# A change to a kernel

A Trainium2 kernel in Tile. Each change is traced through the code before it is run; then its result is given, and at the end why.

## The inputs

From the reference program:

~~~python
D_MODEL = 1024
BATCH = 1
SEQ = 512
DEPTH = 1
HEAD_DIM = 64
A_HEADS = 8
A_KV_HEADS = 2
A_WINDOW = 128
B_HEADS = 8
B_KV_GROUPS = 2
CMP_BLOCK = 32
CMP_STRIDE = 16
CMP_HIDDEN = 256
SLC_BLOCK = 64
SLC_TOPK = 16
NSA_WINDOW = 512
NUM_BUCKETS = 32
MAX_DISTANCE = 128
D_FF = 2816
CONV_WIDTH = 3
Q_BLOCK = 128
EPS = 1e-6
NEG = -1e30
BIG = 1e30
A_Q_DIM = A_HEADS * HEAD_DIM
A_KV_DIM = A_KV_HEADS * HEAD_DIM
B_Q_DIM = B_HEADS * HEAD_DIM
B_KV_DIM = B_KV_GROUPS * HEAD_DIM
B_GATE_DIM = 3 * B_HEADS
IN_SPLITS = (A_Q_DIM, A_KV_DIM, A_KV_DIM, B_Q_DIM, B_KV_DIM, B_KV_DIM, B_KV_DIM, B_KV_DIM, B_KV_DIM, B_KV_DIM, B_GATE_DIM, D_MODEL, D_MODEL)
IN_DIM = sum(IN_SPLITS)
IN_OFFSETS = tuple(int(o) for o in np.cumsum(IN_SPLITS)[:-1])
kernel_name = 'hybrid_swa_nsa_convffn'
_drawn_inputs = setup_inputs
def setup_inputs(seed: int = 0) -> dict:
    key = jax.random.key(seed)
    ks = jax.random.split(key, 20)
    f32 = jnp.float32
    def nrm(k, shape, scale):
        return jax.random.normal(k, shape, f32) * scale
    L, D = DEPTH, D_MODEL
    cmp_in = CMP_BLOCK * HEAD_DIM
    return {
        'x': nrm(ks[0], (BATCH, SEQ, D), 1.0),
        'norm_mix': 1.0 + nrm(ks[1], (L, D), 0.02),
        'w_in': nrm(ks[2], (L, D, IN_DIM), D ** -0.5),
        'attn_sinks': nrm(ks[3], (L, A_HEADS), 0.5),
        'cmp_pos_k': nrm(ks[4], (L, CMP_BLOCK, HEAD_DIM), 0.1),
        'cmp_w1_k': nrm(ks[5], (L, cmp_in, CMP_HIDDEN), cmp_in ** -0.5),
        'cmp_w2_k': nrm(ks[6], (L, CMP_HIDDEN, HEAD_DIM), CMP_HIDDEN ** -0.5),
        'cmp_pos_v': nrm(ks[7], (L, CMP_BLOCK, HEAD_DIM), 0.1),
        'cmp_w1_v': nrm(ks[8], (L, cmp_in, CMP_HIDDEN), cmp_in ** -0.5),
        'cmp_w2_v': nrm(ks[9], (L, CMP_HIDDEN, HEAD_DIM), CMP_HIDDEN ** -0.5),
        'w_up_a': nrm(ks[10], (L, A_Q_DIM, D), A_Q_DIM ** -0.5),
        'w_up_b': nrm(ks[11], (L, B_Q_DIM, D), B_Q_DIM ** -0.5),
        'w_out': nrm(ks[12], (L, D, D), D ** -0.5),
        'norm_ffn': 1.0 + nrm(ks[13], (L, D), 0.02),
        'w_ffn_in': nrm(ks[14], (L, D, 2 * D_FF), D ** -0.5),
        'conv_w': nrm(ks[15], (L, CONV_WIDTH, 2 * D_FF), CONV_WIDTH ** -0.5),
        'conv_b': nrm(ks[16], (L, 2 * D_FF), 0.01),
        'w_ffn_out': nrm(ks[17], (L, D_FF, D), D_FF ** -0.5),
        'rel_bias_table': nrm(ks[18], (NUM_BUCKETS, A_HEADS + B_HEADS), 0.5),
        'norm_final': 1.0 + nrm(ks[19], (D,), 0.02),
    }
def setup_inputs(seed=0):
    import zlib
    import numpy as np
    out = dict(_drawn_inputs(seed))
    spreads = {}
    factors = {'norm_mix': 8.0,
     'attn_sinks': 51.86,
     'cmp_pos_k': 8.0,
     'cmp_pos_v': 10.525,
     'norm_ffn': 3.65,
     'conv_b': 7.658,
     'norm_final': 8.065}
    for name, (base, spread) in spreads.items():
        noise = np.random.default_rng([zlib.crc32(name.encode()), seed]).standard_normal(out[name].shape)
        drawn = base * np.exp(spread * noise) if base else spread * noise
        out[name] = __import__('jax').numpy.asarray(drawn.astype(out[name].dtype))
    for name, factor in factors.items():
        out[name] = (out[name] * factor).astype(out[name].dtype)
    return out
~~~

## The kernel

This version passes the check below. Parts that the changes do not touch are left out, as marked.

~~~python
import numpy as np
import concourse.bass as bass
import concourse.tile as tile
from concourse import mybir
from concourse.masks import make_identity
F32 = mybir.dt.float32
F32R = mybir.dt.float32r
AF = mybir.ActivationFunctionType
ALU = mybir.AluOpType
PSUM = bass.MemoryType.PSUM
P = 128
S = 512
D = 1024
NT = 4
KD = D // P
FF = 2816
NF = FF // P
EPS = 1e-6
HUGE = 3.0e38
COPIES = 32
AORD = 'ka qa0 qa1 kc qa2 h00 qa3 h01 vc h02 ksl h10 qb0 h11 h03 h12 qb1 h13 kw'
GORD = 'ga0 ga1 ga2 ga3 qb2 ga4 qb3 ga5 ga6 ga7 gb6 gb4 gb5 gb7 gb1 gb2 gb3 gb0 u0 u1 u2 u3'
POOLJ = set('ga0 ga1 ga2 ga3 ga4 ga5 ga6 ga7 gb0 gb1 gb2 gb3 gb4 gb6 gb7 h00 h02 h10 h12 h13 ka kc ksl qa2 qa3 qb0 qb1 qb2'.split())
U1J = (0, 1, 2)
WOP = (3, 4, 5, 6, 7)
RATIO = (1.6, 0.34, 1.5, 1.69)
HPJ = 24
BORD = ((3, 2, 1, 0), (1, 3, 2, 0))
FIRST = '''
# ... lines 30 to 35 left out
NPA, NPB = (1, 2, 3), (2, 3)
BANKS = dict(mm=2, sc=2, pt=3, o=1)
SPLIT, CUT = 3, 256
RAW = 3
BLK = {}
for _n, _c in [("kc", 1280), ("vc", 1408), ("ka", 512), ("qa0", 0), ("qa1", 128), ("qa2", 256), ("qa3", 384),
               ("ksl", 1536), ("kw", 1792), ("qb0", 768), ("qb1", 896), ("qb2", 1024), ("qb3", 1152)]:
    BLK[_n] = (len(BLK), _c)
for _i in range(8):
    BLK[f"ga{_i}"] = (len(BLK), 2072 + 128 * _i)
for _i in range(8):
    BLK[f"gb{_i}"] = (len(BLK), 3096 + 128 * _i)
NV = 408
ZW = 640
ZA = 384
def hybrid(tc, x, wv, wblk, w1, w2, wua, wub, wout, wfi, wfo, nmix, nffn, nfin, sinks, par, table, onehot, out):
    nc = tc.nc
    V, A, G = nc.vector, nc.scalar, nc.gpsimd
    T = nc.tensor
    def bc(ap, n):
        return bass.AP(tensor=ap.tensor, offset=ap.offset, ap=[[0, P], [1, n]])
    import contextlib
    es = contextlib.ExitStack()
    with es:
        C = es.enter_context(tc.tile_pool(name="const", bufs=1))
        SM = es.enter_context(tc.tile_pool(name="small", bufs=4))
        SL = es.enter_context(tc.tile_pool(name="slots", bufs=1))
        WR = es.enter_context(tc.tile_pool(name="wring", bufs=3))
        ea = contextlib.ExitStack()
        AT = ea.enter_context(tc.tile_pool(name="attn", bufs=2))
        PS = es.enter_context(tc.tile_pool(name="psum", bufs=2, space=PSUM))
        DR = es.enter_context(tc.tile_pool(name="scratch", bufs=1, space=bass.MemoryType.DRAM))
        def slot(i, shape, dt, name):
            return SL.tile(shape, dt, tag=f"s{i}", name=name)
        def bank(tag, name):
            return PS.tile([P, 512], F32, tag=tag, name=name, bufs=BANKS[tag])
        f = lambda t: t.bitcast(F32)
        def split(hi, lo, src, eng=None):
            A.copy(hi, src)
            step = 256 if eng is G else 1 << 20
            n = hi.shape[-1]
            for c in range(0, n, step):
                sl = (slice(None),) * (len(hi.shape) - 1) + (slice(c, min(c + step, n)),)
                (eng or V).tensor_tensor(lo[sl], src[sl], f(hi)[sl], op=ALU.subtract)
        def weight(src, name, eng=None):
            raw = WR.tile([P, 1024], F32, tag="raw", name=f"raw_{name}", bufs=RAW)
            nc.sync.dma_start(raw, src)
            hl = WR.tile([P, 2, 1024], F32R, tag="hl", name=f"hl_{name}", bufs=3)
            split(hl[:, 0], hl[:, 1], raw, eng)
            return hl
        def three(ps, wh, wl, xh, xl, start, stop):
            T.matmul(ps, wh, xh, start=start, stop=False)
            T.matmul(ps, wh, xl, start=False, stop=False)
            T.matmul(ps, wl, xh, start=False, stop=stop)
        x01 = slot(4, [P, 2, D], F32, "x01")
        x23 = slot(5, [P, 2, D], F32, "x23")
        xt = [(x01, x23)[t // 2][:, t % 2] for t in range(NT)]
        halves = [slice(0, 512), slice(512, 1024)]
        gx = slot(6, [33, D + 256 + 16], F32, "gx")
        grow, tab = gx[:1, :D], gx[:, D + 256 :]
        tabc = gx[:, D : D + 256].rearrange("p (b c h) -> p b c h", b=2, h=8)
        gr = slot(14, [1, 2, D], F32R, "gr")
        og = slot(15, [P, 2, ZA + ZW], F32, "og")
        oh, gsb = og[:33, 0], og[:, 1]
        nsink = SM.tile([P, 8], F32, tag="n8", name="nsink", bufs=1)
        wvr = [slot(7 + h, [P, 4, NV], F32, f"wvr{h}") for h in range(2)]
        wvh = [slot(9 + h, [P, 4, NV], F32R, f"wvh{h}") for h in range(2)]
        wvl = [slot(11 + h, [P, 4, NV], F32R, f"wvl{h}") for h in range(2)]
        warm = C.tile([P, 2], F32, name="warm")
        mhalf = warm[:, 1:2]
        ident = C.tile([P, P], F32, name="ident")
        prm = C.tile([P, par.shape[1]], F32, name="prm")
        cw = lambda tap, blk: prm[:, tap * 44 + blk : tap * 44 + blk + 1]
        cb = lambda blk: prm[:, 132 + blk : 133 + blk]
        pos = [prm[:, 176:192], prm[:, 192:208]]
        valid0 = prm[:, 208:209]
        def rstd_of(ssq, name):
            r = SM.tile([P, 1], F32, tag="rstd", bufs=3, name=f"rstd_{name}")
            V.tensor_scalar(r, ssq, 1.0 / D, EPS, op0=ALU.mult, op1=ALU.add)
            G.tensor_tensor(r, r, mhalf, op=ALU.pow)
            return r
        def transposed(h, dsth, dstl, t, kh, name):
            pt = bank("pt", f"tp_{name}_{t}_{kh}")
            for k in range(4):
                T.transpose(pt[:, k * P : (k + 1) * P], h[:, (4 * kh + k) * P : (4 * kh + k + 1) * P], ident)
            pv = pt.rearrange("p (k q) -> p k q", k=4)
            split(dsth[kh][:, :, t * P : (t + 1) * P], dstl[kh][:, :, t * P : (t + 1) * P], pv)
# ... lines 123 to 126 left out
        VB = slot(13, [P, NT, 4, P], F32R, "VB")
        gate = C.tile([P, NT, 3, 8], F32, name="gate")
        VA = slot(16, [P, NT, 2, P], F32R, "VA")
        one = VA.rearrange("p t n d -> p (t n d)")[:, :512]
        junk = WR.tile([P, D], F32, tag="raw", name="junk", bufs=RAW)
        first = FIRST.split()
        st, ps_v, tp_x, out_v = {}, {}, {}, {}
        pgs = ((0, ZA, 0), (ZA, ZA + 512, 1), (ZA + 512, ZA + ZW, 1))
        def wv_of(w, h, c):
            return w[h][:, 2 * c : 2 * c + 2]
        def busy(n):
            for i in range(n):
                T.matmul(bank("mm", "idle"), one[:, :P], one, start=True, stop=True)
        def out_of(t):
            if t not in out_v:
                ps = ps_v[t][:, 0:384].rearrange("p (n d) -> p n d", d=64)
                out_v[t] = ps[:, 0:2], ps[:, 2:6], SM.tile([P, 24], F32, tag="eg", name=f"eg{t}", bufs=2)
            return out_v[t]
        def do(u):
# ... lines 146 to 156 left out
            elif what in ("sq", "sqa", "sqb"):
                t = n[0]
                if t not in st:
                    st[t] = [SM.tile([P, c], F32, tag=g, bufs=3, name=f"{g}x_{t}") for g, c in (("s2", 2), ("ssq", 1), ("rstd", 1))]
# ... lines 161 to 212 left out
            elif what == "pg":
                V.tensor_copy(tabc, tab.rearrange("p (b h) -> p b h", b=2)[:, :, None].to_broadcast([33, 2, 16, 8]))
                for i, (c0, c1, b) in enumerate(pgs):
                    pgs_t.append(bank("pt", f"pg{c0}"))
                    T.matmul(pgs_t[i][:, : c1 - c0], tabc[:, b].rearrange("p c h -> p (c h)"), oh[:, c0:c1], start=True, stop=True)
            elif what == "pgc":
                for i, (c0, c1, b) in enumerate(pgs):
                    A.copy(gsb[:, c0:c1], pgs_t[i][:, : c1 - c0])
            else:
                raise ValueError(u)
        xlast, pgs_t = [None, None], []
        with tc.manual_schedule():
            V.memset(f(one), 1.0)
            V.memset(warm[:, 0:1], 0.0)
            V.memset(mhalf, -0.5)
            make_identity(nc, ident)
            G.memset(tab, 1.0)
            nc.scalar.dma_start(grow, nmix)
            A.activation(warm[:, 0:1], warm[:, 0:1], AF.Exp)
            for h in range(2):
                nc.sync.dma_start(xt[0][:, halves[h]], x[0:P, halves[h]])
            for h in range(2):
                for c in range(2):
                    nc.sync.dma_start(wv_of(wvr, h, c), wv[h][:, 2 * c : 2 * c + 2])
                if h == 0:
                    nc.sync.dma_start(xt[1], x[P : 2 * P])
            for t in range(2, NT):
                nc.sync.dma_start(xt[t], x[t * P : (t + 1) * P])
            nc.sync.dma_start(tab[:32], table)
            nc.sync.dma_start(oh, onehot)
            nc.sync.dma_start(prm, par)
            nc.sync.dma_start(nsink, bc(sinks, 8))
            gam = [bank("sc", f"gam{h}") for h in range(2)]
            for u in first:
                do(u)
        jobs, done = [], set()
        def proj_job(name, evac, tag="mm"):
            def run(hl):
                ps = bank(tag, f"p_{name}")
                for k in range(KD):
                    sl = slice(k * P, (k + 1) * P)
                    three(ps, hl[:, 0, sl], hl[:, 1, sl], xh(k), xl(k), k == 0, k == KD - 1)
                    yield 0.64
                evac(ps)
            jobs.append((name, lambda: weight(wblk[BLK[name][0]], name, G if name in POOLJ else None), run))
        def hp(on=True):
            return tc.high_priority() if on else contextlib.nullcontext()
        def filler():
            with tc.issue_after(xlast[0].ins), tc.issue_after(xlast[1].ins):
                i, nxt = 0, jobs[0][1]()
            while nxt is not None:
                name, _, run = jobs[i]
                cur, nxt, i = nxt, None, i + 1
                if i < len(jobs):
                    with hp(i >= HPJ), tc.issue_after(xlast[0].ins), tc.issue_after(xlast[1].ins):
                        nxt = jobs[i][1]()
                yield from run(cur)
                done.add(name)
                yield 0.0
        budget = [0.0]
        fl = []
        def fill(us):
            budget[0] += us
            while budget[0] > 0 and fl:
                try:
                    budget[0] -= next(fl[0])
                except StopIteration:
                    fl.clear()
        def need(*names):
            while not done.issuperset(names):
                next(fl[0])
        cx = slot(14, [P, 2016], F32, "cx")
        X = cx[:, :992].rearrange("p (s c) -> p s c", s=16)
        acc1 = [cx[:, 992 + 256 * i : 1248 + 256 * i] for i in range(2)]
        w2r = cx[:, 1504:].rearrange("p (i k c d) -> p i k c d", i=2, k=2, c=2)
        VC = C.tile([32, 2, P], F32R, name="VC")
        VZ = C.tile([P, 4, P], F32R, name="VZ")
        G.memset(f(VZ), 0.0)
        NC = 31
        XX = {}
        def blocks_of(i):
            def evac(ps):
                XX[i] = slot((11, 8)[i], [P, 16, P], F32R, f"XX{i}")
                for c in (62, 126):
                    G.memset(f(XX[i])[:, :, c : c + 2], 0.0)
                for g in range(2):
                    src = ps[64 * g : 64 * g + 64].rearrange("p (c s) -> p s c", s=16)
                    for lp in range(2):
                        for jh in range(2):
                            V.tensor_tensor(
                                X[64 * lp : 64 * lp + 64, 8 * jh : 8 * jh + 8, 31 * g : 31 * g + 31],
                                src[:, lp::2, jh : jh + NC],
                                pos[i][64 * lp : 64 * lp + 64, 8 * jh : 8 * jh + 8, None].to_broadcast([64, 8, NC]),
                                op=ALU.add,
                            )
                split(XX[i][:, :, 0:62], XX[i][:, :, 64:126], X)
            return evac
        def h1_job(i, b):
            def run(hl):
                hl = hl.rearrange("p l (j n) -> p l j n", j=4)
                ph = bank("mm", f"h1_{i}{b}")
                for jj in range(4):
                    for l in range(2):
                        T.matmul(ph[:, :256], XX[i][:, 4 * b + jj], hl[:, l, jj], start=(jj == 0 and l == 0), stop=(jj == 3 and l == 1))
                yield 0.86
                ac = acc1[i]
                if b == 0:
                    A.copy(ac, ph[:, :256])
                else:
                    V.tensor_tensor(ac, ac, ph[:, :256], op=ALU.add)
                if b < 3:
                    return
                hb = AT.tile([62, 256], F32, tag="P", name=f"hb{i}", bufs=8)
                hp = AT.tile([62, 256], F32, tag="P", name=f"hp{i}", bufs=8)
                u = AT.tile([62, 256], F32, tag="P", name=f"u{i}", bufs=8)
                A.copy(hb, ac[64:126])
                V.tensor_tensor(hp, ac[0:62], hb, op=ALU.add)
                A.activation(u, hp, AF.Square)
                V.tensor_scalar(u, u, 0.044715, 1.0, op0=ALU.mult, op1=ALU.add)
                V.tensor_tensor(u, u, hp, op=ALU.mult)
                A.activation(hb, u, AF.Tanh, scale=0.7978845608028654)
                V.scalar_tensor_tensor(hb, hb, 1.0, hp, op0=ALU.add, op1=ALU.mult)
                pt = bank("sc", f"hT{i}")
                for k in range(2):
                    T.transpose(pt[:, 64 * k : 64 * k + 62], hb[:, k * P : (k + 1) * P], ident[:62, :62])
                hT = AT.tile([P, 2, 62], F32, tag="P", name=f"hT_{i}", bufs=8)
                A.mul(hT, pt[:, :128].rearrange("p (k c) -> p k c", k=2)[:, :, :62], 0.5)
                pk = bank("sc", f"cmp_{i}")
                if i == 0:
                    for k in range(2):
                        T.matmul(pk[:, :62], w2r[:, 0, k].rearrange("p c d -> p (c d)"), hT[:, k], start=(k == 0), stop=(k == 1))
                    pv = pk[:, :62].rearrange("p (g c) -> p g c", g=2)
                    ks = KS()
                    G.memset(f(ks)[:, :, :, NC:32], 0.0)
                    split(ks[:, :, 0, :NC], ks[:, :, 1, :NC], pv)
                else:
                    for g in range(2):
                        for k in range(2):
                            T.matmul(pk[:NC, 64 * g : 64 * g + 64], hT[:, k, 31 * g : 31 * g + 31], w2r[:, 1, k, 0], start=(k == 0), stop=(k == 1))
                    pv = pk[:NC, :128].rearrange("p (g d) -> p g d", g=2)
                    split(VC[:NC, :, 0:64], VC[:NC, :, 64:128], pv)
            jobs.append((f"h1_{i}{b}", lambda: weight(w1[i, b], f"w1_{i}_{b}", G if f"h{i}{b}" in POOLJ else None), run))
        def keys(tile_, c0=0):
            def evac(ps):
                for g in range(2):
                    src = ps[64 * g : 64 * g + 64]
                    if c0 is None:
                        src = src.rearrange("p (b k) -> p b k", b=NT)
                        hi, lo = tile_()[:, g, 0, :, 2:], tile_()[:, g, 1, :, 2:]
                    else:
                        hi, lo = tile_()[:, g, 0, c0 : c0 + S], tile_()[:, g, 1, c0 : c0 + S]
                    A.copy(hi[0:64], src)
                    A.copy(hi[64:128], src)
                    V.tensor_tensor(lo[0:64], src, f(hi)[0:64], op=ALU.subtract)
                    V.tensor_tensor(lo[64:128], src, f(hi)[0:64], op=ALU.subtract)
            return evac
        def queries(tile_, r0):
            def evac(ps):
                for c in range(2):
                    a, b = slice(64 * c, 64 * c + 64), slice(64 - 64 * c, 128 - 64 * c)
                    hi = tile_()[a, r0 + c]
                    A.mul(hi, ps[a], -0.125)
                    V.scalar_tensor_tensor(tile_()[b, r0 + c], ps[a], -0.125, f(hi), op0=ALU.mult, op1=ALU.subtract)
            return evac
        made = {}
        def lazy(name, i, shape, dt=F32R):
            def get():
                if name not in made:
                    made[name] = slot(i, shape, dt, name)
                return made[name]
            return get
        def ka():
            if "KA" not in made:
                made["KA"] = slot(6, [P, 2112], F32R, "KA")[:, :2080].rearrange("p (g l b k) -> p g l b k", g=2, l=2, b=NT)
                G.memset(f(made["KA"])[:, :, :, :, 0:2], 0.0)
            return made["KA"]
        KA = ka
        KS = lazy("KS", 7, [P, 2, 2, 32 + S])
        KW = lazy("KW", 8, [P, 2, 2, S])
        QA = [lazy(f"QA{g}", 4 + g, [P, 4, S]) for g in range(2)]
        QB = [lazy(f"QB{g}", (9, 6)[g], [P, 4, S]) for g in range(2)]
        YA = [lazy(f"YA{g}", (12, 15)[g], [P, 2, 2, S]) for g in range(2)]
        YB = [lazy(f"YB{g}", (14, 9)[g], [P, 2, 2, S]) for g in range(2)]
        GA = [lazy(f"GA{h}", 4 + h, [P, 4, S], F32) for h in range(2)]
        GB = [lazy(f"GB{h}", (11, 16)[h], [P, 4, S], F32) for h in range(2)]
        def gates(Gt, m):
            return lambda ps: A.copy(Gt[m // 4]()[:, m % 4], ps)
        evacs = dict(kc=blocks_of(0), vc=blocks_of(1), ka=keys(KA, None), ksl=keys(KS, 32), kw=keys(KW),
                     qa0=queries(QA[0], 0), qa1=queries(QA[0], 2), qa2=queries(QA[1], 0), qa3=queries(QA[1], 2),
                     qb0=queries(QB[0], 0), qb1=queries(QB[0], 2))
        for nm in AORD.split():
            if nm[0] == "h":
                h1_job(int(nm[1]), int(nm[2]))
            else:
                proj_job(nm, evacs[nm])
        sig, last_exp, last_y = [None], [None], [None]
        def gates_a():
            if not sig[0]:
                need(*(f"ga{m}" for m in range(8)))
                with tc.issue_after(last_exp[0].ins):
                    for h in range(2):
                        sig[0] = A.activation(GA[h](), GA[h](), AF.Sigmoid)
        def exp(*a, **k):
            with tc.issue_after(sig[0].ins) if sig[0] else contextlib.nullcontext():
                last_exp[0] = A.activation(a[0], a[1], AF.Exp, **k)
        def up_job(mp):
            def run(hl):
                gates_a()
                for mm in range(2):
                    m = 2 * mp + mm
                    ps = bank("mm", f"up0_{m}")
                    for k in range(4):
                        sl = slice((mm * 4 + k) * P, (mm * 4 + k + 1) * P)
                        y = YA[k // 2]()[:, k % 2]
                        three(ps, hl[:, 0, sl], hl[:, 1, sl], y[:, 0], y[:, 1], k == 0, k == 3)
                        yield 0.64
                    gt = GA[m // 4]()[:, m % 4]
                    V.tensor_tensor(gt, gt, ps, op=ALU.mult)
            jobs.append((f"u{mp}", lambda: weight(wua[mp], f"up0_{mp}", G), run))
        for nm in GORD.split():
            if nm[0] == "u":
                up_job(int(nm[1]))
            elif nm[0] == "q":
                proj_job(nm, queries(QB[1], 2 * (int(nm[2]) - 2)))
            else:
                proj_job(nm, gates(GA if nm[1] == "a" else GB, int(nm[2])))
        fl.append(filler())
        need(AORD.split()[0])
        for i in range(2):
            for c in range(2):
                nc.sync.dma_start(w2r[:, i, :, c], w2[i].rearrange("(k p) d -> p k d", p=P))
        gdr = DR.tile([COPIES, 8, ZA + ZW], F32, name="gdr")
        rows = gdr.rearrange("(u c) h z -> u (c h) z", u=2)
        for u in range(2):
            nc.sync.dma_start(rows[u], gsb)
        gd = gdr[:, :, :]
        def toeplitz(dst, h0, nh, col, n):
            w = ZA + ZW
            for p0 in range(0, P, COPIES):
                nc.sync.dma_start(
                    dst[p0 : p0 + COPIES],
                    bass.AP(tensor=gd.tensor, offset=gd.offset + h0 * w + col + 127 - p0,
                            ap=[[8 * w - 1, COPIES], [w, nh], [1, n]]),
                )
        TA = slot(10, [P, 2112], F32, "TA")[:, :2064].rearrange("p (h y) -> p h y", h=8)
        V.tensor_scalar(TA[:, :, P], nsink, -1.0, None, op0=ALU.mult)
        V.memset(TA[:, :, P + 1], 1e30)
        toeplitz(TA[:, :, :P], 0, 8, 0, P)
        toeplitz(TA[:, :, P + 2 :], 0, 8, P, P)
        def scores(ptile, Q, r, b, Kt, g, c0, n, Tt, h, y0, nm, cmp=None):
            ps = bank("sc", "scores")
            q = Q[:, r, b * P : (b + 1) * P]
            lo = 32 if cmp else 0
            T.matmul(ps[:, : lo + n], q, Kt[:, g, 0, c0 - lo : c0 + n], start=True, stop=False)
            T.matmul(ps[:, : lo + n], q, Kt[:, g, 1, c0 - lo : c0 + n], start=False, stop=True)
            if cmp:
                cmp(ps)
                ps = ps[:, lo:]
            V.tensor_tensor_reduce(ptile[:, :n], ps[:, :n], Tt[:, h, y0 : y0 + n], 1.0, HUGE, ALU.add, ALU.min, nm)
            return 2 * max(0.107, n * 0.00042)
        def probs_T(srcs, n, kslice):
            pt = bank("pt", "pT")
            for r in range(4):
                T.transpose(pt[:n, r * P : (r + 1) * P], srcs[r][:, kslice], ident)
            ph = AT.tile([P, 512], F32R, tag="pth", name="pth")
            pl = AT.tile([P, 512], F32R, tag="ptl", name="ptl")
            split(ph[:n], pl[:n], pt[:n])
            return ph, pl
        def o_out(po, dst, b):
            tmp = AT.tile([64, 512], F32, tag="otmp", name="otmp", bufs=1)
            A.copy(tmp, po[64:128])
            y = AT.tile([P, 2, P], F32, tag="oy", name="oy")
            t4 = tmp.rearrange("p (a c q) -> p a c q", a=2, c=2)
            p4 = po[0:64].rearrange("p (a c q) -> p a c q", a=2, c=2)
            for c in range(2):
                V.tensor_tensor(y[64 * c : 64 * c + 64], p4[:, :, c], t4[:, :, c], op=ALU.add)
            sl = slice(b * P, (b + 1) * P)
            last_y[0] = A.copy(dst[:, :, 0, sl], y)
            V.tensor_tensor(dst[:, :, 1, sl], y, f(dst[:, :, 0, sl]), op=ALU.subtract)
        def unit_a(b, g):
# ... lines 493 to 495 left out
            def s1():
                nm = SM.tile([P, 4], F32, tag="nma", name="nma", bufs=2)
                sm = SM.tile([P, 4], F32, tag="sma", name="sma", bufs=2)
                pr = []
                for r in range(4):
                    p = AT.tile([P, 512], F32, tag="P", name="Pa", bufs=8)
# ... lines 502 to 531 left out
        def unit_b(b, g, br, st):
# ... lines 533 to 535 left out
            def s1():
                Q, Tt = QB[g](), TB[g]
                nm = SM.tile([P, 4], F32, tag="nmb", name="nmb", bufs=2)
                sm = SM.tile([P, 4], F32, tag="smb", name="smb", bufs=2)
# ... lines 540 to 542 left out
                if br == 1:
                    nc_, sc_ = (SM.tile([P, 4], F32, tag=t_, name=t_, bufs=2) for t_ in ("nmc", "smc"))
                    pcs = mine["pcs"] = AT.tile([P, 4, 32], F32, tag="pcs", name="pcs")
                    pv = pcs[:, :, :ncmp]
                    G.memset(pcs[:, :, ncmp:], 0.0)
                def cmp_max(r, src):
                    V.tensor_tensor_reduce(pcs[:, r, :ncmp], src, Tt[:, r, ys], 1.0, HUGE, ALU.add, ALU.min, nc_[:, r : r + 1])
                def cmp_soft():
                    V.tensor_tensor(pv, pv, nc_[:, :, None].to_broadcast([P, 4, ncmp]), op=ALU.subtract)
                    exp(pv, pv, scale=-1.0)
                    V.tensor_reduce(sc_, pv, axis=mybir.AxisListType.X, op=ALU.add)
                    V.reciprocal(sc_, sc_)
                    V.tensor_tensor(sc_, sc_, gate[:, b, 0, 4 * g : 4 * g + 4], op=ALU.mult)
                    V.tensor_tensor(pv, pv, sc_[:, :, None].to_broadcast([P, 4, ncmp]), op=ALU.mult)
# ... lines 557 to 567 left out
                for r in range(4):
                    p = AT.tile([P, 512], F32, tag="P", name="Pb", bufs=8)
# ... lines 570 to 580 left out
            def cmp_T():
                pt = bank("pt", "pcT")
                T.transpose(pt[:, :P], mine["pcs"].rearrange("p r c -> p (r c)"), ident)
                ph = AT.tile([P, 512], F32R, tag="pth", name="pch")
                pl = AT.tile([P, 512], F32R, tag="ptl", name="pcl")
                split(ph[:, :P], pl[:, :P], pt[:, :P])
                return ph[:, :P], pl[:, :P]
            def s2():
# ... lines 589 to 603 left out
                for i in range(len(todo) + 1):
# ... lines 605 to 613 left out
                    prev = cur
                    yield 0.86
                if br == 2:
                    o_out(po, YB[g](), b)
                yield 0.0
            return s1, s2
        pend = [None]
        def step(gen, ratio):
            if gen is None:
                return False
            try:
                fill(next(gen) * RATIO[ratio])
                return True
            except StopIteration:
                return False
        def run_unit(unit, ratio):
            g1 = unit[0]() if unit else None
            g2 = pend[0][1]() if pend[0] else None
            while True:
                a = step(g1, ratio)
                b = step(g2, ratio)
                if not (a or b):
                    break
            pend[0] = unit
        need("ka", "qa0", "qa1")
        for b in range(NT):
            run_unit(unit_a(b, 0), 0)
        need("qa2", "qa3")
        for b in range(NT):
            run_unit(unit_a(b, 1), 1)
        TB = []
        for g in range(2):
            TB.append(slot((11, 10)[g], [P, 4, 512], F32, f"TB{g}"))
            toeplitz(TB[g], 4 * g, 4, ZA, 512)
            if g:
                gates_a()
            need(*(("ksl", "qb0", "qb1", "kw", "h1_03", "h1_13"), ("qb2", "qb3"))[g])
            for r in range(4):
                A.copy(VZ[32 * r : 32 * r + NC, r], f(VC)[:NC, g])
            for b in BORD[g]:
# ... lines 654 to 656 left out
        run_unit(None, 3)
        if fl:
            need(*GORD.split())
        GA, GB = [t() for t in GA], [t() for t in GB]
        YA, YB = [t() for t in YA], [t() for t in YB]
        ea.close()
        AT = es.enter_context(tc.tile_pool(name="ffn", bufs=2))
        tags = [t_ for i in range(4) for t_ in ("mm", "pt", "sc", "o") if BANKS[t_] > i]
        cyc = [0]
        def dense(name):
            cyc[0] += 1
            return bank(tags[cyc[0] % 8], name)
        with tc.issue_after(last_y[0].ins):
            for m in range(8):
                A.activation(GB[m // 4][:, m % 4], GB[m // 4][:, m % 4], AF.Sigmoid)
        MH = [slot(7 + h, [P, 4, S], F32R, f"MH{h}") for h in range(2)]
        ML = [slot((13, 6)[h], [P, 4, S], F32R, f"ML{h}") for h in range(2)]
        for mp in range(4):
            hl = weight(wub[mp], f"up1_{mp}", G if mp in U1J else None)
            for mm in range(2):
                m = 2 * mp + mm
                ps = dense(f"up1_{m}")
                for k in range(4):
                    sl = slice((mm * 4 + k) * P, (mm * 4 + k + 1) * P)
                    y = YB[k // 2][:, k % 2]
                    three(ps, hl[:, 0, sl], hl[:, 1, sl], y[:, 0], y[:, 1], k == 0, k == 3)
                gt = GB[m // 4][:, m % 4]
                V.tensor_tensor(gt, gt, ps, op=ALU.mult)
                V.tensor_tensor(gt, gt, GA[m // 4][:, m % 4], op=ALU.add)
                split(MH[m // 4][:, m % 4], ML[m // 4][:, m % 4], gt)
        NS = slot(12, [P, D], F32, "nffn")
        nc.sync.dma_start(NS, bc(nffn, D))
        X1 = [slot((14, 15)[h], [P, 2, D], F32, f"X1_{h}") for h in range(2)]
        x1 = [X1[t // 2][:, t % 2] for t in range(NT)]
        for t in range(NT):
            nc.sync.dma_start(x1[t], x[t * P : (t + 1) * P])
        hls = []
        for k in range(KD):
            weng = G if k in WOP else None
            if k < 3:
                hl = weight(wout[k], f"wout{k}", weng)
            else:
                raw = WR.tile([P, 1024], F32, tag="raw", name=f"raw_wo{k}", bufs=RAW)
                nc.sync.dma_start(raw, wout[k])
                hl = slot((10, 0, 1, 2, 3)[k - 3], [P, 2, 1024], F32R, f"hl_wo{k}")
                split(hl[:, 0], hl[:, 1], raw, weng)
            hls.append(hl)
        hTh = [slot(4 + h, [P, 4, S], F32R, f"hTh{h}") for h in range(2)]
        hTl = [slot((9, 16)[h], [P, 4, S], F32R, f"hTl{h}") for h in range(2)]
        for t in range(NT):
            acc = [bank(("mm", "sc", "o", "mm", "sc")[(2 * t + h) % 5], f"wo{t}{h}") for h in range(2)]
            for h in range(2):
                for k in range(KD):
# ... lines 710 to 712 left out
            s2 = SM.tile([P, 2], F32, tag="s2", bufs=3, name=f"s2_{t}")
            for h in range(2):
                sl = slice(h * 512, (h + 1) * 512)
                V.tensor_tensor(x1[t][:, sl], x1[t][:, sl], acc[h], op=ALU.add)
                junk = AT.tile([P, D], F32, tag="junk", name=f"junk2{t}{h}", bufs=1)
                A.activation(junk[:, :512], x1[t][:, sl], AF.Square, accum_out=s2[:, h : h + 1])
            ssq = SM.tile([P, 1], F32, tag="ssq", bufs=3, name=f"ssq2_{t}")
            V.tensor_tensor(ssq, s2[:, 0:1], s2[:, 1:2], op=ALU.add)
            r = rstd_of(ssq, f"n2_{t}")
            hn = AT.tile([P, D], F32, tag="hn", name=f"hn{t}", bufs=1)
# ... lines 723 to 726 left out
        AH = [slot(slots_h[i], [P, 4, S], F32R, f"AH{i}") for i in range(6)]
        AL = [slot(slots_l[i], [P, 4, S], F32R, f"AL{i}") for i in range(4)]
        AL += [AT.tile([P, (4, 2)[i], S], F32R, name=f"ALx{i}", bufs=1) for i in range(2)]
        for i in range(NF):
            cv = []
            for half in range(2):
# ... lines 733 to 735 left out
                for c0, c1 in ((0, CUT), (CUT, 512)) if 2 * i + half < SPLIT else ((0, 512),):
                    for k in range(KD):
                        sl = slice(k * P, (k + 1) * P)
                        three(ps[:, c0:c1], hl[:, 0, sl], hl[:, 1, sl], hTh[k // 4][:, k % 4, c0:c1], hTl[k // 4][:, k % 4, c0:c1],
                              k == 0, k == KD - 1)
                c = AT.tile([P, S], F32, tag=f"cv{half}", name=f"cv{blk}")
                A.activation(c, ps, AF.Identity, scale=cw(2, blk), bias=cb(blk))
                V.scalar_tensor_tensor(c[:, 1:], ps[:, : S - 1], cw(1, blk), c[:, 1:], op0=ALU.mult, op1=ALU.add)
                V.scalar_tensor_tensor(c[:, 2:], ps[:, : S - 2], cw(0, blk), c[:, 2:], op0=ALU.mult, op1=ALU.add)
                cv.append(c)
            A.activation(cv[1], cv[1], AF.Silu)
            V.tensor_tensor(cv[0], cv[0], cv[1], op=ALU.mult)
            split(AH[i // 4][:, i % 4], AL[i // 4][:, i % 4], cv[0])
        NFN = slot(4, [P, D], F32, "nfin")
        nc.sync.dma_start(NFN, bc(nfin, D))
        s3 = SM.tile([P, 8], F32, tag="n8", name="s3", bufs=1)
        s2s = [s3[:, 2 * t : 2 * t + 2] for t in range(NT)]
        def fo_mm(po, t, hl, kk, k):
            ah = AH[k // 4][:, k % 4, t * P : (t + 1) * P]
            al = AL[k // 4][:, k % 4, t * P : (t + 1) * P]
            wh, wl = hl[:, 0, kk * 512 : (kk + 1) * 512], hl[:, 1, kk * 512 : (kk + 1) * 512]
            T.matmul(po[t], ah, wh, start=(k == 0), stop=False)
            T.matmul(po[t], ah, wl, start=False, stop=False)
            T.matmul(po[t], al, wh, start=False, stop=(k == NF - 1))
        for h in range(2):
            po = [dense(f"fo{h}{t}") for t in range(NT)]
# ... lines 762 to 770 left out
            for t in range(NT):
# ... lines 772 to 774 left out
                junk = AT.tile([P, D], F32, tag="junk", name=f"junk3{t}{h}", bufs=1)
# ... lines 776 to 784 left out
                for c in range(2):
                    sl = slice(512 + 256 * c, 768 + 256 * c)
                    V.tensor_tensor(xo[:, sl], xo[:, sl], po[t][:, 256 * c : 256 * c + 256], op=ALU.add)
                    sc = SM.tile([P, 1], F32, tag="ssq", bufs=3, name=f"ssq3_{t}{c}")
                    A.activation(junk[:, sl], xo[:, sl], AF.Square, accum_out=sc)
                    V.scalar_tensor_tensor(ms, sc, 1.0 / D, ms, op0=ALU.mult, op1=ALU.add)
                r = SM.tile([P, 1], F32, tag="rstd", bufs=3, name=f"rstd_n3_{t}")
                G.tensor_tensor(r, ms, mhalf, op=ALU.pow)
                V.scalar_tensor_tensor(xo[:, 512:], xo[:, 512:], r, NFN[:, 512:], op0=ALU.mult, op1=ALU.mult)
                A.mul(xo[:, :512], xo[:, :512], r)
                for c in (1, 0):
                    nc.sync.dma_start(out[t * P : (t + 1) * P, halves[c]], xo[:, halves[c]])
def _bucket(d):
    import math
    d = np.maximum(d, 0)
    big = 16 + (np.log(np.maximum(d, 1).astype(np.float32) / np.float32(16)) / math.log(8.0) * 16).astype(np.int32)
    return np.where(d < 16, d, np.minimum(big, 31))
def _onehot():
    oh = np.zeros((33, ZA + ZW), np.float32)
    for c0, dist, hi in ((0, 255 - np.arange(ZA), 128), (ZA, 511 - np.arange(ZW), 1 << 30)):
        b = _bucket(dist)
        oh[b, c0 + np.arange(len(dist))] = -1.0
        oh[32, c0 : c0 + len(dist)] = np.where((dist < 0) | (dist >= hi), 1e30, 0.0)
    return oh
# ... lines 809 to 821 left out
    par = np.concatenate([cols44(n(conv_w)[0]), cols44(n(conv_b)[0]), posr(cmp_pos_k), posr(cmp_pos_v),
                          (np.arange(P) >= 31).astype(np.float32)[:, None]], axis=1)
# ... lines 824 to 827 left out
        wv=c(wvc.reshape(2, 4, P, NV).transpose(0, 2, 1, 3)),
        wblk=kblk(cols, KD),
        w1=c(w1s).reshape(2, 4, P, 1024),
        w2=c(np.stack([n(cmp_w2_k)[0], n(cmp_w2_v)[0]])),
        wua=up(n(w_up_a)[0]), wub=up(n(w_up_b)[0]),
        wout=c(n(w_out)[0]).reshape(KD, P, D),
        wfi=c(np.stack([fib[:NF], fib[NF:]], axis=1)).reshape(2 * NF, P, 1024),
        wfo=c(fo).reshape(2, NF // 2, P, 1024),
        nmix=c(n(norm_mix)), nffn=c(n(norm_ffn)), nfin=c(n(norm_final))[None],
        sinks=c(n(attn_sinks)), par=c(par), table=c(n(rel_bias_table)), onehot=_onehot(),
    )
def kernel(**inputs):
# ... lines 840 to 844 left out
    for name, a in _layout(**inputs).items():
        arrays[f"in_{name}_dram"] = a
        args[name] = nc.dram_tensor(f"in_{name}_dram", a.shape, mybir.dt.from_np(a.dtype), kind="ExternalInput").ap()
    out = nc.dram_tensor("out_0_dram", (S, D), F32, kind="ExternalOutput").ap()
# ... lines 849 to 853 left out
~~~

## The check

Each version is built for the chip and then run in the instruction-level simulator with its race detector on. The run must end, and the outputs must be finite and agree with the reference within bounds. A version can fail by a data race, a semaphore race, a deadlock, NaN or inf, wrong values, a read of memory that it has not written, or a refusal by the build. The simulator fills memory that was never written with NaN and refuses most reads of bytes that still belong to an earlier tile. Tile gives a tile its slot at its first write; tiles of one tag take their slots in the order in which the code first writes them, while other ready work may be reordered; a deadlock over slots is found when the kernel is built. The race detector takes semaphore waits and drains, with what follows from them, as order. Queue order serves between TensorE's matmuls and transposes, except in the row-tile case below; on another engine it does not order a compute instruction's write after an earlier compute instruction's read, whatever the distance. It also counts as data races, when nothing orders them, two engines on one PSUM bank and 32-partition quadrant, reads included; two matmuls from different row tiles of one tiling mode into one bank and quadrant; and two Pool instructions in which different Q7 cores both read or both write the same 16 partitions, the cores being counted from each operand's start partition. A wait on an engine's compute instruction covers its earlier compute instructions. Most reads of SBUF or PSUM bytes last written under another tensor's name are refused, padding included.

## Change 1, to the kernel above

~~~diff
--- before.py
+++ after.py
@@ -48,22 +48,75 @@
 NV = 408
 ZW = 640
 ZA = 384
+def order_of(n):
+    return range(n)
+class Later:
+    def __init__(self, make):
+        self.make, self.made = make, None
+    def now(self):
+        if self.made is None:
+            self.made = self.make()
+        return self.made
+    def __getitem__(self, at):
+        return Later(lambda: self.now()[at])
+    def rearrange(self, *a, **k):
+        return Later(lambda: self.now().rearrange(*a, **k))
+    def bitcast(self, dt):
+        return Later(lambda: self.now().bitcast(dt))
+    def to_broadcast(self, shape):
+        return Later(lambda: self.now().to_broadcast(shape))
+def now(a):
+    return a.now() if isinstance(a, Later) else a
+class Steps:
+    def __init__(self):
+        self.steps, self.writing, self.cuts, self.result = [], True, True, {}
+    def cut(self):
+        self.cuts = True
+    def engine(self, real):
+        return Engine(self, real)
+    def pool(self, real):
+        return Pool(self, real)
+    def add(self, real, name, a, k):
+        if self.cuts or real is not self.merging or self.steps[-1][0] is not real:
+            self.steps.append((real, []))
+            self.cuts = False
+        self.steps[-1][1].append((name, a, k))
+        return len(self.steps) - 1
+    def issue(self, i):
+        real, calls = self.steps[i]
+        for name, a, k in calls:
+            self.result[i] = getattr(real, name)(*(now(v) for v in a), **{n: now(v) for n, v in k.items()})
+class Engine:
+    def __init__(self, rec, real):
+        self.rec, self.real = rec, real
+    def __getattr__(self, name):
+        if not self.rec.writing:
+            return getattr(self.real, name)
+        return lambda *a, **k: self.rec.add(self.real, name, a, k)
+class Pool:
+    def __init__(self, rec, real):
+        self.rec, self.real = rec, real
+    def tile(self, *a, **k):
+        if not self.rec.writing:
+            return self.real.tile(*a, **k)
+        return Later(lambda: self.real.tile(*a, **k))
 def hybrid(tc, x, wv, wblk, w1, w2, wua, wub, wout, wfi, wfo, nmix, nffn, nfin, sinks, par, table, onehot, out):
     nc = tc.nc
-    V, A, G = nc.vector, nc.scalar, nc.gpsimd
-    T = nc.tensor
+    rec = Steps()
+    rec.merging = nc.tensor
+    V, A, G, T, Q = (rec.engine(e) for e in (nc.vector, nc.scalar, nc.gpsimd, nc.tensor, nc.sync))
     def bc(ap, n):
         return bass.AP(tensor=ap.tensor, offset=ap.offset, ap=[[0, P], [1, n]])
     import contextlib
     es = contextlib.ExitStack()
     with es:
         C = es.enter_context(tc.tile_pool(name="const", bufs=1))
-        SM = es.enter_context(tc.tile_pool(name="small", bufs=4))
-        SL = es.enter_context(tc.tile_pool(name="slots", bufs=1))
-        WR = es.enter_context(tc.tile_pool(name="wring", bufs=3))
+        SM = rec.pool(es.enter_context(tc.tile_pool(name="small", bufs=4)))
+        SL = rec.pool(es.enter_context(tc.tile_pool(name="slots", bufs=1)))
+        WR = rec.pool(es.enter_context(tc.tile_pool(name="wring", bufs=3)))
         ea = contextlib.ExitStack()
-        AT = ea.enter_context(tc.tile_pool(name="attn", bufs=2))
-        PS = es.enter_context(tc.tile_pool(name="psum", bufs=2, space=PSUM))
+        AT = rec.pool(ea.enter_context(tc.tile_pool(name="attn", bufs=2)))
+        PS = rec.pool(es.enter_context(tc.tile_pool(name="psum", bufs=2, space=PSUM)))
         DR = es.enter_context(tc.tile_pool(name="scratch", bufs=1, space=bass.MemoryType.DRAM))
         def slot(i, shape, dt, name):
             return SL.tile(shape, dt, tag=f"s{i}", name=name)
@@ -72,14 +125,15 @@
         f = lambda t: t.bitcast(F32)
         def split(hi, lo, src, eng=None):
             A.copy(hi, src)
-            step = 256 if eng is G else 1 << 20
-            n = hi.shape[-1]
-            for c in range(0, n, step):
-                sl = (slice(None),) * (len(hi.shape) - 1) + (slice(c, min(c + step, n)),)
-                (eng or V).tensor_tensor(lo[sl], src[sl], f(hi)[sl], op=ALU.subtract)
+            if eng is None:
+                V.tensor_tensor(lo, src, f(hi), op=ALU.subtract)
+                return
+            for c in range(0, 1024, 256):
+                sl = slice(c, c + 256)
+                eng.tensor_tensor(lo[:, sl], src[:, sl], f(hi)[:, sl], op=ALU.subtract)
         def weight(src, name, eng=None):
             raw = WR.tile([P, 1024], F32, tag="raw", name=f"raw_{name}", bufs=RAW)
-            nc.sync.dma_start(raw, src)
+            Q.dma_start(raw, src)
             hl = WR.tile([P, 2, 1024], F32R, tag="hl", name=f"hl_{name}", bufs=3)
             split(hl[:, 0], hl[:, 1], raw, eng)
             return hl
@@ -104,6 +158,7 @@
         warm = C.tile([P, 2], F32, name="warm")
         mhalf = warm[:, 1:2]
         ident = C.tile([P, P], F32, name="ident")
+        make_identity(nc, ident)
         prm = C.tile([P, par.shape[1]], F32, name="prm")
         cw = lambda tap, blk: prm[:, tap * 44 + blk : tap * 44 + blk + 1]
         cb = lambda blk: prm[:, 132 + blk : 133 + blk]
@@ -221,30 +276,29 @@
             else:
                 raise ValueError(u)
         xlast, pgs_t = [None, None], []
-        with tc.manual_schedule():
-            V.memset(f(one), 1.0)
-            V.memset(warm[:, 0:1], 0.0)
-            V.memset(mhalf, -0.5)
-            make_identity(nc, ident)
-            G.memset(tab, 1.0)
-            nc.scalar.dma_start(grow, nmix)
-            A.activation(warm[:, 0:1], warm[:, 0:1], AF.Exp)
-            for h in range(2):
-                nc.sync.dma_start(xt[0][:, halves[h]], x[0:P, halves[h]])
-            for h in range(2):
-                for c in range(2):
-                    nc.sync.dma_start(wv_of(wvr, h, c), wv[h][:, 2 * c : 2 * c + 2])
-                if h == 0:
-                    nc.sync.dma_start(xt[1], x[P : 2 * P])
-            for t in range(2, NT):
-                nc.sync.dma_start(xt[t], x[t * P : (t + 1) * P])
-            nc.sync.dma_start(tab[:32], table)
-            nc.sync.dma_start(oh, onehot)
-            nc.sync.dma_start(prm, par)
-            nc.sync.dma_start(nsink, bc(sinks, 8))
-            gam = [bank("sc", f"gam{h}") for h in range(2)]
-            for u in first:
-                do(u)
+        V.memset(f(one), 1.0)
+        V.memset(warm[:, 0:1], 0.0)
+        V.memset(mhalf, -0.5)
+        G.memset(tab, 1.0)
+        A.dma_start(grow, nmix)
+        A.activation(warm[:, 0:1], warm[:, 0:1], AF.Exp)
+        for h in range(2):
+            Q.dma_start(xt[0][:, halves[h]], x[0:P, halves[h]])
+        for h in range(2):
+            for c in range(2):
+                Q.dma_start(wv_of(wvr, h, c), wv[h][:, 2 * c : 2 * c + 2])
+            if h == 0:
+                Q.dma_start(xt[1], x[P : 2 * P])
+        for t in range(2, NT):
+            Q.dma_start(xt[t], x[t * P : (t + 1) * P])
+        Q.dma_start(tab[:32], table)
+        Q.dma_start(oh, onehot)
+        Q.dma_start(prm, par)
+        Q.dma_start(nsink, bc(sinks, 8))
+        gam = [bank("sc", f"gam{h}") for h in range(2)]
+        for u in first:
+            do(u)
+            rec.cut()
         jobs, done = [], set()
         def proj_job(name, evac, tag="mm"):
             def run(hl):
@@ -255,17 +309,13 @@
                     yield 0.64
                 evac(ps)
             jobs.append((name, lambda: weight(wblk[BLK[name][0]], name, G if name in POOLJ else None), run))
-        def hp(on=True):
-            return tc.high_priority() if on else contextlib.nullcontext()
         def filler():
-            with tc.issue_after(xlast[0].ins), tc.issue_after(xlast[1].ins):
-                i, nxt = 0, jobs[0][1]()
+            i, nxt = 0, jobs[0][1]()
             while nxt is not None:
                 name, _, run = jobs[i]
                 cur, nxt, i = nxt, None, i + 1
                 if i < len(jobs):
-                    with hp(i >= HPJ), tc.issue_after(xlast[0].ins), tc.issue_after(xlast[1].ins):
-                        nxt = jobs[i][1]()
+                    nxt = jobs[i][1]()
                 yield from run(cur)
                 done.add(name)
                 yield 0.0
@@ -275,12 +325,15 @@
             budget[0] += us
             while budget[0] > 0 and fl:
                 try:
+                    rec.cut()
                     budget[0] -= next(fl[0])
+                    rec.cut()
                 except StopIteration:
                     fl.clear()
         def need(*names):
             while not done.issuperset(names):
                 next(fl[0])
+                rec.cut()
         cx = slot(14, [P, 2016], F32, "cx")
         X = cx[:, :992].rearrange("p (s c) -> p s c", s=16)
         acc1 = [cx[:, 992 + 256 * i : 1248 + 256 * i] for i in range(2)]
@@ -314,7 +367,9 @@
                 for jj in range(4):
                     for l in range(2):
                         T.matmul(ph[:, :256], XX[i][:, 4 * b + jj], hl[:, l, jj], start=(jj == 0 and l == 0), stop=(jj == 3 and l == 1))
-                yield 0.86
+                    if jj == 1:
+                        yield 0.43
+                yield 0.43
                 ac = acc1[i]
                 if b == 0:
                     A.copy(ac, ph[:, :256])
@@ -405,16 +460,14 @@
                 h1_job(int(nm[1]), int(nm[2]))
             else:
                 proj_job(nm, evacs[nm])
-        sig, last_exp, last_y = [None], [None], [None]
+        sig, last_y = [None], [None]
         def gates_a():
             if not sig[0]:
                 need(*(f"ga{m}" for m in range(8)))
-                with tc.issue_after(last_exp[0].ins):
-                    for h in range(2):
-                        sig[0] = A.activation(GA[h](), GA[h](), AF.Sigmoid)
+                for h in range(2):
+                    sig[0] = A.activation(GA[h](), GA[h](), AF.Sigmoid)
         def exp(*a, **k):
-            with tc.issue_after(sig[0].ins) if sig[0] else contextlib.nullcontext():
-                last_exp[0] = A.activation(a[0], a[1], AF.Exp, **k)
+            A.activation(a[0], a[1], AF.Exp, **k)
         def up_job(mp):
             def run(hl):
                 gates_a()
@@ -440,16 +493,16 @@
         need(AORD.split()[0])
         for i in range(2):
             for c in range(2):
-                nc.sync.dma_start(w2r[:, i, :, c], w2[i].rearrange("(k p) d -> p k d", p=P))
+                Q.dma_start(w2r[:, i, :, c], w2[i].rearrange("(k p) d -> p k d", p=P))
         gdr = DR.tile([COPIES, 8, ZA + ZW], F32, name="gdr")
         rows = gdr.rearrange("(u c) h z -> u (c h) z", u=2)
         for u in range(2):
-            nc.sync.dma_start(rows[u], gsb)
+            Q.dma_start(rows[u], gsb)
         gd = gdr[:, :, :]
         def toeplitz(dst, h0, nh, col, n):
             w = ZA + ZW
             for p0 in range(0, P, COPIES):
-                nc.sync.dma_start(
+                Q.dma_start(
                     dst[p0 : p0 + COPIES],
                     bass.AP(tensor=gd.tensor, offset=gd.offset + h0 * w + col + 127 - p0,
                             ap=[[8 * w - 1, COPIES], [w, nh], [1, n]]),
@@ -622,7 +675,9 @@
             if gen is None:
                 return False
             try:
-                fill(next(gen) * RATIO[ratio])
+                us = next(gen)
+                rec.cut()
+                fill(us * RATIO[ratio])
                 return True
             except StopIteration:
                 return False
@@ -657,8 +712,12 @@
         run_unit(None, 3)
         if fl:
             need(*GORD.split())
-        GA, GB = [t() for t in GA], [t() for t in GB]
-        YA, YB = [t() for t in YA], [t() for t in YB]
+        with tc.manual_schedule():
+            for i in order_of(len(rec.steps)):
+                rec.issue(i)
+        rec.writing = False
+        GA, GB = [now(t()) for t in GA], [now(t()) for t in GB]
+        YA, YB = [now(t()) for t in YA], [now(t()) for t in YB]
         ea.close()
         AT = es.enter_context(tc.tile_pool(name="ffn", bufs=2))
         tags = [t_ for i in range(4) for t_ in ("mm", "pt", "sc", "o") if BANKS[t_] > i]
@@ -666,7 +725,7 @@
         def dense(name):
             cyc[0] += 1
             return bank(tags[cyc[0] % 8], name)
-        with tc.issue_after(last_y[0].ins):
+        with tc.issue_after(rec.result[last_y[0]].ins):
             for m in range(8):
                 A.activation(GB[m // 4][:, m % 4], GB[m // 4][:, m % 4], AF.Sigmoid)
         MH = [slot(7 + h, [P, 4, S], F32R, f"MH{h}") for h in range(2)]
@@ -685,11 +744,11 @@
                 V.tensor_tensor(gt, gt, GA[m // 4][:, m % 4], op=ALU.add)
                 split(MH[m // 4][:, m % 4], ML[m // 4][:, m % 4], gt)
         NS = slot(12, [P, D], F32, "nffn")
-        nc.sync.dma_start(NS, bc(nffn, D))
+        Q.dma_start(NS, bc(nffn, D))
         X1 = [slot((14, 15)[h], [P, 2, D], F32, f"X1_{h}") for h in range(2)]
         x1 = [X1[t // 2][:, t % 2] for t in range(NT)]
         for t in range(NT):
-            nc.sync.dma_start(x1[t], x[t * P : (t + 1) * P])
+            Q.dma_start(x1[t], x[t * P : (t + 1) * P])
         hls = []
         for k in range(KD):
             weng = G if k in WOP else None
@@ -697,7 +756,7 @@
                 hl = weight(wout[k], f"wout{k}", weng)
             else:
                 raw = WR.tile([P, 1024], F32, tag="raw", name=f"raw_wo{k}", bufs=RAW)
-                nc.sync.dma_start(raw, wout[k])
+                Q.dma_start(raw, wout[k])
                 hl = slot((10, 0, 1, 2, 3)[k - 3], [P, 2, 1024], F32R, f"hl_wo{k}")
                 split(hl[:, 0], hl[:, 1], raw, weng)
             hls.append(hl)
@@ -747,7 +806,7 @@
             V.tensor_tensor(cv[0], cv[0], cv[1], op=ALU.mult)
             split(AH[i // 4][:, i % 4], AL[i // 4][:, i % 4], cv[0])
         NFN = slot(4, [P, D], F32, "nfin")
-        nc.sync.dma_start(NFN, bc(nfin, D))
+        Q.dma_start(NFN, bc(nfin, D))
         s3 = SM.tile([P, 8], F32, tag="n8", name="s3", bufs=1)
         s2s = [s3[:, 2 * t : 2 * t + 2] for t in range(NT)]
         def fo_mm(po, t, hl, kk, k):
@@ -793,7 +852,7 @@
                 V.scalar_tensor_tensor(xo[:, 512:], xo[:, 512:], r, NFN[:, 512:], op0=ALU.mult, op1=ALU.mult)
                 A.mul(xo[:, :512], xo[:, :512], r)
                 for c in (1, 0):
-                    nc.sync.dma_start(out[t * P : (t + 1) * P, halves[c]], xo[:, halves[c]])
+                    Q.dma_start(out[t * P : (t + 1) * P, halves[c]], xo[:, halves[c]])
 def _bucket(d):
     import math
     d = np.maximum(d, 0)
~~~

### Trace

1. The diff, hunk by hunk.
- New classes `Later`, `Steps`, `Engine`, `Pool`. Calls on V, A, G, T and the new Q are recorded; tiles of SM, SL, WR, AT and PS become deferred.
- `split`: with `eng` it slices `[:, c:c+256]` up to 1024; without `eng` it makes one V subtract.
- `make_identity` moves up, outside the recorder.
- The opening loses its own `tc.manual_schedule()`.
- `filler` loses `issue_after` and `hp`; `fill`, `need` and `step` gain `rec.cut()`.
- `h1_job` yields 0.43 twice instead of 0.86 once.
- `gates_a` and `exp` lose their ordering wrappers.
- `nc.sync` becomes `Q` for the DMAs.
- After the attention, all steps are issued in `order_of(len(rec.steps))` under `tc.manual_schedule()`. `GA`, `GB`, `YA` and `YB` are then resolved, and `last_y` goes through `rec.result`.

2. Do deferred values reach every engine call resolved? `issue` maps `now` over positional and keyword arguments. The printed operands use indexing, `rearrange`, `bitcast` and `to_broadcast`, and all four exist on `Later`. The base tile is memoised by `self.made`, so two views share one tile. `gdr`, `prm`, `ident`, `VC`, `VZ` and `gate` come from C or DR, which stay real. `hi.shape`, which `Later` lacks, is gone from `split`. No printed line asks for a missing attribute.

3. Does the name `Q` clash? `scores(ptile, Q, ...)` and `Q, Tt = QB[g](), TB[g]` are local to their functions, and neither starts a DMA there. `weight` and `toeplitz` see the engine.

4. `split` with an engine: `weight` passes `hl[:, 0]` of [P, 1024], so four slices (0, 256, 512, 768) cover it; the `wout` path has the same shape. Callers inside the unprinted part of `do` cannot be seen, and nothing rests on them.

5. `last_y[0] = A.copy(...)` now holds the index returned by `add`. ACT calls never merge, because `real is not self.merging` opens a new step. `rec.result[index]` is therefore that copy's instruction, and `.ins` is valid after issuing.

6. `make_identity` writes the real `ident` before any recorded step, and the transposes that read it come later. Tile supplies the wait.

7. Issue order is the next question. Formerly only the opening was under `manual_schedule`; the filler and the units were open to reordering, so a first write with no free slot could stand aside while other ready work ran. Now `order_of(n)` returns `range(n)`, so everything up to `run_unit(None, 3)` is issued in recorded order. A new tile of a one-buffer tag is therefore safe on this point if it is recorded after the last access of the tag's earlier tile. The tags are checked next.

8. Rings first. `hl` and `raw` have three slots; `filler` holds `cur` and `nxt`, which is two. Tag `P` has eight: four tiles per `s1`, with the pending unit's four still live. The last `h1` job of each kind takes `hb`, `hp`, `u` and `hT`, also four. Inside `need`, between units, that is 4 + 4 = 8 and fits. Printed `sc` and `pt` banks are read in the same step that fills them.

9. Slot tags, `bufs=1`. s4: `x01`, `QA0`, `GA0`; the `ga` jobs come in GORD, after the unit_a(·, 0) scores. s6: `gx`, `KA`, `QB1`; `qb2` follows all of unit_a's `s1`. s8: `wvr1`, `XX1`, `KW`; AORD ends `qb1 h13 kw`, so `KW` is written after the last `XX1` reader. s14: `cx` then `YB0`, after the `need` that includes `h1_13`. These agree with recorded order.

10. s11: `wvl0`, `XX0` (`(11, 8)[i]`, i = 0), `TB0` (`(11, 10)[g]`, g = 0), `GB0`. `XX0` is written by `kc` and read by `h1_00` to `h1_03`. `TB0` is first written by `toeplitz(TB[g], 4 * g, 4, ZA, 512)`. That line stands before `need(("ksl", "qb0", "qb1", "kw", "h1_03", "h1_13") ...)`. Is `h1_03` already done by fill at that point?

11. Count the filler work after `need("ka", "qa0", "qa1")`. In AORD order: kc 5.12, qa2 5.12, h00 0.86, qa3 5.12, h01 0.86, vc 5.12, h02 0.86, ksl 5.12, h10 0.86, qb0 5.12, h11 0.86, h03 0.86. The sum is 35.9. Splitting 0.86 into 0.43 twice leaves it unchanged.

12. Count the budget. `scores` returns about 0.22 for some 258 columns, so four heads give about 0.87 per `s1`. The bodies of `unit_a` are partly left out; if its `s2` yields 0.86 for each of about three trips, as the printed `unit_b` does, it gives 2.6. Group 0: (4 × 0.87 + 3 × 2.6) × 1.6, about 18. Group 1: (4 × 0.87 + 4 × 2.6) × 0.34, about 4.7. The total of about 23 ends near `vc`, far short of `h03`. Reaching 35.9 would need about 4.7 per `s2`, near twice the estimate. `need("qa2", "qa3")` adds at most up to `qa3`, the fourth job. So `h1_03` is still unrecorded when `TB0`'s DMAs are recorded.

13. Follow the order at that point. First trip, p0 = 0: the `Q` DMA into `TB0[0:32]` needs slot s11, which `XX0` holds until the `h1_03` matmuls. Those matmuls read `hl` of `w1_0_3`, whose `Q.dma_start(raw, src)` is recorded after the toeplitz DMAs, because `filler` prefetches only one job ahead (during h11). The SP queue stands at `TB0`, the `w1_0_3` load stands behind it, and `XX0` is not released. The cycle closes: TB0 waits for the `XX0` release, that waits for `h1_03`, that waits for the weight DMA, and that waits behind `TB0`. Before the change, later ready loads could pass the blocked one.

14. Remaining places. `exp` against the Sigmoid loses order edges only, while the data dependencies through tiles stay with Tile. `TB1` in s10 follows `TA`, whose readers ended in unit_a's `s1`. `w2r` loads follow `ka`, and their reader is `h1_03`. No value or initialisation fault shows in these.

15. Weighing: the s11 order is fixed by printed lines, apart from the estimate of unit_a's yields, which has a wide margin. The forecast is a slot deadlock, found while the kernel is built. The remaining doubt is that the unseen yields are larger than assumed.

Verdict before the run: it deadlocks (chance of passing: 17 in 100).

### Result

The version deadlocked.

~~~text
DeadlockException: Deadlock detected!
Tile nffn_3727 (needed by I-3728, InstDMACopy from kernel.py::747) is waiting for a slot of tag 's12' of pool 'slots' (bufs=1); all of that tag's slots are held by YA0_668.
Tile TB0_1161 (needed by I-1162, InstDMACopy from kernel.py::88) is waiting for a slot of tag 's11' of pool 'slots' (bufs=1); all of that tag's slots are held by XX0_638.
Tile X1_1_3730 (needed by I-3733, InstDMACopy from kernel.py::751) is waiting for a slot of tag 's15' of pool 'slots' (bufs=1); all of that tag's slots are held by YA1_1013.
If the tiles on a line above must be live at the same time, raise bufs= for their tag or give some of them another tag.
  line 908, in kernel: with _tile.TileContext(nc, schedule_with_timeline_sim=True) as tc:
~~~

## Trying a fix

Steps 10 to 13 found it: TB0_1161's toeplitz DMA, I-1162, is recorded before h1_03, the last reader of XX0_638 in s11. The nffn_3727 and X1_1_3730 lines concern code after the replay, behind YA0_668 and YA1_1013. The existing need must precede toeplitz.

~~~diff
--- before.py
+++ after.py
@@ -700,8 +700,8 @@
         for g in range(2):
             TB.append(slot((11, 10)[g], [P, 4, 512], F32, f"TB{g}"))
-            toeplitz(TB[g], 4 * g, 4, ZA, 512)
             if g:
                 gates_a()
             need(*(("ksl", "qb0", "qb1", "kw", "h1_03", "h1_13"), ("qb2", "qb3"))[g])
+            toeplitz(TB[g], 4 * g, 4, ZA, 512)
             for r in range(4):
                 A.copy(VZ[32 * r : 32 * r + NC, r], f(VC)[:NC, g])
~~~

The weight load and matmuls of h1_03 now precede the first write of TB0, so s11 can pass on in recorded order. Next on s11 is GB0, written by gb1 after fourteen earlier GORD projections, about 72 units of work. The group 0 units likely fill about 60, so TB0's readers should come first. That margin rests on yields left out, and a second ordering fault may have been hidden; passing is the likelier end. Chance of passing: 72 in 100.

The patched version passed the check.

The run confirms that the `s11` cycle is gone and that no second fault appears; the patched version was not run on a chip. The patch cures the fault for the check. It gives up the early position of both `TB` loads in the recorded order. `h1_03` alone frees `XX0`, so "must precede" is too strong for the whole `need`: by the printed lines, `need("h1_03")` before group 0's `toeplitz` would break the cycle; this narrower form was not run. Moving `TB1` was not tested alone, and the forecast's 60 guessed at left-out yields.

## Why change 1 failed

In a fixed order, a one-buffer tag's new tile may be first written only where neither the last access, read or write, of the old tile nor anything that access waits for has to be issued behind that write. This follows from the check's text, by which a slot is given at first write, and from the message. Before the change these lines stood in the same order but outside `tc.manual_schedule()`, so the loads and matmuls of `h1_03` could go before the blocked DMA.

On a chip. The build stops while the instructions are being ordered, so no program exists and nothing reaches a chip.

The trace in hindsight. The trace's forecast was right, and by the real cause. Steps 10, 11 and 13 hold. Step 12 rested on a guess for the left-out `unit_a`.

Step 8 is false in "Printed `sc` and `pt` banks are read in the same step that fills them": `pg` fills three `pt` banks and the separate unit `pgc` reads them. Step 14 is false in "their reader is `h1_03`": `h1_13` also reads `w2r[:, 1, k, 0]`.

The doubt about larger unseen yields is settled by the deadlock, and the pass of the patched version bears out the order of `s11`.

To carry over. When code that a scheduler could reorder is put into one fixed recorded order, check for each tag, one-buffer or ring, the last access of the tile whose slot a new tile takes. Neither that access nor anything it waits for may have to be issued behind the new tile's first write, prefetched and lazily run jobs included.
